# A change to a kernel

A Trainium2 kernel in Tile. Each change is traced through the code before it is run; then its result is given, and at the end why.

## The inputs

From the reference program:

~~~python
D_MODEL = 1024
BATCH = 1
SEQ = 256
DEPTH = 2
GRID_W = 64
CTX_LEN = 256
N_MIXERS = 2
RET_HEADS = 4
RET_QK_DIM = D_MODEL // RET_HEADS
RET_V_DIM = 2 * D_MODEL // RET_HEADS
RET_CHUNK = 128
NAT_HEAD_DIM = 32
NAT_HEADS = D_MODEL // NAT_HEAD_DIM
NAT_WIN_ROWS = 8
NAT_WIN_COLS = 16
MLP_HIDDEN = 4 * D_MODEL
ROPE_BASE = 10000.0
LN_EPS = 1e-5
DN_ALPHA = (2.0 * DEPTH) ** 0.25
DN_BETA = (8.0 * DEPTH) ** -0.25
N_RET_LAYERS = (DEPTH + 1) // 2
N_NAT_LAYERS = DEPTH // 2
kernel_name = 'hybrid_retention_natten_dit'
_drawn_inputs = setup_inputs
def setup_inputs(seed: int = 0) -> dict:
    key = jax.random.key(seed)
    ks = jax.random.split(key, 17)
    f32 = jnp.float32
    def nrm(k, shape, scale):
        return jax.random.normal(k, shape, f32) * scale
    qk_w = RET_HEADS * RET_QK_DIM
    v_w = RET_HEADS * RET_V_DIM
    base_decay = jnp.log(-jnp.log(1.0 - 2.0 ** (-5.0 - jnp.arange(RET_HEADS, dtype=f32))))
    return {
        'x': nrm(ks[0], (BATCH, SEQ, D_MODEL), 1.0),
        'c': nrm(ks[1], (BATCH, D_MODEL), 1.0),
        'ctx': nrm(ks[2], (BATCH, CTX_LEN, D_MODEL), 1.0),
        'c_ctx': nrm(ks[3], (D_MODEL,), 1.0),
        'ada_w': nrm(ks[4], (DEPTH, D_MODEL, 6 * D_MODEL), 0.5 * D_MODEL ** -0.5),
        'ada_b': nrm(ks[5], (DEPTH, 6 * D_MODEL), 0.02),
        'ret_w_in': nrm(ks[6], (N_RET_LAYERS, D_MODEL, 2 * qk_w + 2 * v_w), D_MODEL ** -0.5),
        'ret_w_o': nrm(ks[7], (N_RET_LAYERS, v_w, D_MODEL), DN_BETA * v_w ** -0.5),
        'ret_decay': base_decay + nrm(ks[8], (N_RET_LAYERS, 2, RET_HEADS), 0.1),
        'nat_w_in': nrm(ks[9], (N_NAT_LAYERS, D_MODEL, 3 * D_MODEL), D_MODEL ** -0.5),
        'nat_w_o': nrm(ks[10], (N_NAT_LAYERS, D_MODEL, D_MODEL), DN_BETA * D_MODEL ** -0.5),
        'nat_rpb': nrm(ks[11], (N_NAT_LAYERS, NAT_HEADS, 2 * NAT_WIN_ROWS - 1, 2 * NAT_WIN_COLS - 1), 0.1),
        'mlp_w1': nrm(ks[12], (DEPTH, D_MODEL, MLP_HIDDEN), D_MODEL ** -0.5),
        'mlp_w2': nrm(ks[13], (DEPTH, MLP_HIDDEN, D_MODEL), DN_BETA * MLP_HIDDEN ** -0.5),
        'ln_g': 1.0 + nrm(ks[14], (DEPTH, 2, D_MODEL), 0.02),
        'ln_b': nrm(ks[15], (DEPTH, 2, D_MODEL), 0.02),
    }
def setup_inputs(seed=0):
    import zlib
    import numpy as np
    out = dict(_drawn_inputs(seed))
    spreads = {}
    factors = {'ada_b': 3.274, 'nat_rpb': 64.0}
    for name, (base, spread) in spreads.items():
        noise = np.random.default_rng([zlib.crc32(name.encode()), seed]).standard_normal(out[name].shape)
        drawn = base * np.exp(spread * noise) if base else spread * noise
        out[name] = jnp.asarray(drawn.astype(out[name].dtype))
    for name, factor in factors.items():
        out[name] = (out[name] * factor).astype(out[name].dtype)
    return out
~~~

## The kernel

This version passes the check below. Parts that the changes do not touch are left out, as marked.

~~~python
import math
from contextlib import ExitStack
import numpy as np
import concourse.bass as bass
import concourse.tile as tile
from concourse import mybir
from concourse._compat import with_exitstack
F32 = mybir.dt.float32
F32R = mybir.dt.float32r
AF = mybir.ActivationFunctionType
ALU = mybir.AluOpType
PSUM = bass.MemoryType.PSUM
DRAM = bass.MemoryType.DRAM
P = 128
D = 1024
KC = D // P
NT = 512
NLAT = 256
GRID_W = 64
RH = 4
DK = 256
DV = 512
# ... lines 23 to 26 left out
ALPHA = (2.0 * 2) ** 0.25
# ... lines 28 to 30 left out
def make_consts():
    f = np.float32
    parts = []
    def add(name, a):
# ... lines 35 to 45 left out
    row = np.arange(NLAT // GRID_W).astype(f)
    col = np.arange(GRID_W).astype(f)
    inv2 = inv[p % 64]
    for nm, ax in (("row", row), ("col", col)):
# ... lines 50 to 60 left out
        self.tc, self.engine, self.on = tc, engine, on
# ... lines 62 to 97 left out
):
    nc = tc.nc
    pe, act, dve, pool, sp = (
# ... lines 101 to 105 left out
    smp = ec(tc.tile_pool(name="smp", bufs=4))
    cpool = ec(tc.tile_pool(name="cpool", bufs=1))
    rawp = ec(tc.tile_pool(name="rawp", bufs=4))
# ... lines 109 to 112 left out
    dram = ec(tc.tile_pool(name="dram", bufs=1, space=DRAM))
# ... lines 114 to 117 left out
    def nm(s):
        uid[0] += 1
        return f"{s}_{uid[0]}"
    def bank(s="ps"):
        return psp.tile([P, 512], F32, tag="ps", name=nm(s))
    def slot(i, shape, dt, s):
        return arena.tile(shape, dt, tag=f"s{i}", name=nm(s))
    def scr(s, dt=F32):
        return scp.tile([P, 512], dt, tag="scr", name=nm(s))
    def tsl(t):
        return slice(t * P, (t + 1) * P)
    def split(raw_ap, hi_ap, lo_ap, eng=None):
        act.copy(out=hi_ap, in_=raw_ap)
        (eng or dve).tensor_sub(out=lo_ap, in0=raw_ap, in1=hi_ap.bitcast(F32))
# ... lines 132 to 140 left out
    for h in range(RH):
# ... lines 142 to 144 left out
        for u in range(2):
            w_rows(WI, 512 * u, 512, D + h * DK, DK)
        if h:
            for u in range(4):
                w_rows(WI, 256 * u, 256, 2 * D + h * DV, DV)
        for u in range(4):
            w_rows(WI, 256 * u, 256, 4 * D + h * DV, DV)
        for half in range(2):
# ... lines 153 to 157 left out
    for hf in range(2):
        for fp in range(8):
            spec_w1(0, hf * 2048 + fp * 256)
        for half in range(2):
# ... lines 162 to 167 left out
    def spec_nv(half):
        for u in range(4):
            w_rows(NW, 256 * u, 256, 2 * D + half * 512, 512)
    for kind, i in (
        ("q", 0), ("k", 0), ("q", 1), ("v", 0), ("k", 1), ("k", 2), ("q", 2), ("v", 1), ("q", 3), ("k", 3)
    ):
        if kind == "v":
            spec_nv(i)
        else:
            spec_nq(D if kind == "k" else 0, i)
    for us_ in ((0, 1), (2, 3)):
        for half in range(2):
            for u in us_:
                w_rows(NWO, u * 256, 256, half * 512, 512)
    for fp in range(16):
        spec_w1(1, fp * 256)
# ... lines 184 to 186 left out
    for u in range(16):
        for half in range(2):
            if (u, half) == (10, 0):
                scratch_units.add(len(specs))
# ... lines 191 to 196 left out
    def fetch(n, in_scratch=False, at=None):
        for src, k, ncol in specs[len(units) : len(units) + max(n, 0)]:
            raw = rawp.tile([P, k, ncol], F32, tag="raw", name=nm("raw"))
            sp.dma_start(out=raw[:], in_=src.rearrange("(k p) n -> p k n", p=P))
            if in_scratch or len(units) in scratch_units:
                hi, lo = Rows([scr("hi", F32R) for _ in range(k)]), Rows([scr("lo", F32R) for _ in range(k)])
                for i in range(k):
                    act.copy(out=hi[:, i, :], in_=raw[:, i, :])
                    pending.append((lo[:, i, :], raw[:, i, :], hi[:, i, :]))
                units.append((hi, lo))
                continue
            if at is None:
                hi = hip.tile([P, k, ncol], F32R, tag="hi", name=nm("hi"))
                lo = lop.tile([P, k, ncol], F32R, tag="lo", name=nm("lo"))
# ... lines 211 to 213 left out
            act.copy(out=hi[:], in_=raw[:])
            pending.append((lo[:], raw[:], hi[:]))
            units.append((hi, lo))
    def lows(n=100, eng=None):
        for lo, raw, hi in pending[:n]:
            (eng or dve).tensor_sub(out=lo, in0=raw, in1=hi.bitcast(F32))
        del pending[:n]
    def take(n, ahead=WB, open_=0):
        first = taken[0]
        while len(units) < min(first + max(n, ahead), len(specs)):
            fetch(1)
            lows()
        taken[0] = first + n
        assert len(units) - len(pending) >= first + n - open_
        return units[first : first + n]
# ... lines 229 to 231 left out
    crow = scr("crow")[:, :P]
    brow0 = scr("brow0")[:, :P]
    sp.dma_start(out=crow[0:8, :], in_=c.rearrange("a (k p) -> (a k) p", p=P))
    act.dma_start(out=crow[8:16, :], in_=c_ctx.rearrange("(k p) -> k p", p=P))
    act.dma_start(out=cst0[:], in_=consts[:, 0:NC0])
    act.dma_start(out=brow0[0:16, :], in_=ada_b[0][0 : 2 * D].rearrange("(r p) -> r p", p=P))
    def cv(name, p0=0, p1=P):
        o, w = CONST_COLS[name]
        if o < NC0:
            return cst0[p0:p1, o : o + w]
        return cst1[p0:p1, o - NC0 : o - NC0 + w]
    ident = cv("ident")
    lnT = cpool.tile([P, 2, 2, 2, KC], F32, tag="lnT", name="lnT")
    cT = cpool.tile([P, KC, 16, 2], F32, tag="cT", name="cT")
# ... lines 246 to 250 left out
    def first_columns():
        pc = bank("pc")
        pe.transpose(pc[:, 0:16], crow[0:16, :], ident[0:16, 0:16])
        act.activation(out=scol[:].rearrange("p a k -> p (a k)"), in_=pc[:, 0:16], func=AF.Silu)
        for t in range(2):
            dve.tensor_copy(
                out=cT[:, :, :, t], in_=scol[:, t, :].unsqueeze(2).broadcast_to([P, KC, 16])
            )
    def first_biases():
        pc = bank("pc")
# ... lines 261 to 263 left out
    def ln_rows():
        rows = scr("rows")[:, :P]
        sp.dma_start(out=rows[0:32, :], in_=ln_g.rearrange("l i (k p) -> (l i k) p", p=P))
        sp.dma_start(out=rows[32:64, :], in_=ln_b.rearrange("l i (k p) -> (l i k) p", p=P))
        for i, (l, w) in enumerate(COLUMNS):
            sp.dma_start(
                out=rows[64 + 16 * i : 80 + 16 * i, :],
                in_=ada_b[l][3 * w * D : (3 * w + 2) * D].rearrange("(r p) -> r p", p=P),
            )
        return rows
    def ln_columns(rows):
        pc = bank("pc")
        pe.transpose(pc[:, 0:112], rows[0:112, :], ident[0:112, 0:112])
        dve.tensor_copy(out=lnT[:].rearrange("p a b c k -> p (a b c k)"), in_=pc[:, 0:64])
        ab = pc[:, 64:112].rearrange("p (i s k) -> p i s k", i=3, s=2)
        for a in range(2):
            dve.tensor_scalar_add(out=acol[:, :, a], in0=ab[:, :, a], scalar1=float(a))
        lsc = scr("lsc")
        pool.tensor_scalar_mul(out=lsc[0:64, :P], in0=rows[0:64, :], scalar1=ALPHA)
        pool.dma_start(out=lns[:], in_=lsc[0:64, :P])
    still = scr("still", F32R)
# ... lines 285 to 293 left out
    RR = [cpool.tile([P, 2, D], F32, tag=f"R{t}", name=f"R{t}") for t in range(2)]
    R = [RR[t // 2][:, t % 2, :] for t in range(4)]
# ... lines 296 to 300 left out
    def outside():
        neg = scr("neg")
# ... lines 303 to 305 left out
        far = scr("far")
        pool.memset(far[:], BIG)
        dst = rpb_rows[:].rearrange("q (a h) b d c -> (q a) (h b d c)", a=2)
        for i in range(NH * NRR * GRID_W // 1024):
            sp.dma_start(out=dst[:, 512 * i : 512 * i + 512], in_=far[:])
# ... lines 311 to 319 left out
    grow = {}
    for l in range(2):
        for w in range(2):
            grow[l, w] = dram.tile([2, D], F32, tag=f"grow{l}{w}", name=f"grow{l}{w}")
    def ada_load(l, k, offs):
        raw = rawp.tile([P, 2, 512], F32, tag="raw", name=nm("rawa"))
        w_ap = ada_w[l]
        sp.dma_start(
            out=raw[:],
            in_=bass.AP(
                w_ap.tensor,
                w_ap.offset + k * P * 6 * D + offs[0],
                [[6 * D, P], [offs[1] - offs[0], 2], [1, 512]],
# ... lines 333 to 363 stand in the diff
            axis=mybir.AxisListType.X, op=ALU.add, apply_transpose=True,
        )
    def ada_columns(l, w, red, c0, nt):
        pr = bank("pada")
        for j in range(4):
            pe.matmul(
                pr[32 * j : 32 * j + 32, 0 : 8 * nt],
# ... lines 371 to 374 left out
                tile_position=(0, 32 * j),
            )
        dve.tensor_add(
            out=mods[l, w][:, :, c0 : c0 + 4, :],
            in0=(
                pr[:, 0:16].rearrange("p (t s k) -> p s k t", t=2, s=2)
                if nt == 2
                else pr[:, 0:8].rearrange("p (s k) -> p s k", s=2).unsqueeze(3).broadcast_to([P, 2, 4, 2])
# ... lines 383 to 385 left out
    def ada_gate(l, w, red, nt):
        tmp = scr("gate")[0:32, :]
        bias, tot, row = tmp[:, 0:32], tmp[:, 64 : 64 + 32 * nt], tmp[:, 128 : 128 + 32 * nt]
        g = (3 * w + 2) * D
        pool.dma_start(out=bias, in_=ada_b[l][g : g + D].rearrange("(b i) -> b i", i=32))
        pr = bank("pada")
        pe.matmul(
            pr[0:32, 0 : 32 * nt], lhsT=cv("fold"), rhs=red[:, :nt].rearrange("p t b -> p (t b)"),
            start=True, stop=True, tile_position=(0, 0),
        )
        dve.transpose(out=tot, in_=pr[0:32, 0 : 32 * nt])
        dve.tensor_add(
            out=row.rearrange("p (t i) -> p t i", t=nt), in0=tot.rearrange("p (t i) -> p t i", t=nt),
            in1=bias.unsqueeze(1).broadcast_to([32, nt, 32]),
        )
        for t in range(nt):
# ... lines 402 to 411 stand in the diff
        sp.dma_start(out=raw[:], in_=w_ap.rearrange("(k p) n -> p k n", p=P))
        return raw
    def weigh(acc, raw, t, k, first):
        col = scol[:, t, k : k + 1]
        if first:
            dve.tensor_scalar_mul(out=acc, in0=raw, scalar1=col)
        else:
            dve.scalar_tensor_tensor(out=acc, in0=raw, scalar=col, in1=acc, op0=ALU.mult, op1=ALU.add)
    due = []
    def flush():
        while due:
            due.pop(0)()
# ... lines 424 to 460 stand in the diff
                        weigh(spare(t), raw[:, kk, :], t, 2 * (n % 4) + kk, n % 4 == 0 and kk == 0)
                dve.on = False
                if n % 4 == 3:
                    yield
                    for t in range(nt):
                        folded(red, spare(t), t, 512 * (n // 4), 512)
            else:
# ... lines 468 to 474 stand in the diff
                    for t in range(nt):
                        folded(red, acc[:, t], t, 0, D)
            if n == KC - 1:
                if part < 2:
                    due.append(lambda a=(l, w, red, 4 * part, nt): ada_columns(*a))
                else:
                    due.append(lambda a=(l, w, red, nt): ada_gate(*a))
# ... lines 482 to 488 stand in the diff
                flush()
                bg_done[0] += 1
                next(bgs, None)
    def bg_until(n):
        while bg_done[0] < n:
            bg()
    def load_gate(l, w, nt=2, eng=nc.scalar):
        G = cpool.tile([P, 2, D], F32, tag="G", name=nm("G"))
        gt = grow[l, w]
        for t in range(nt):
            eng.dma_start(out=G[:, t, :], in_=gt[t : t + 1, :].broadcast_to([P, D]))
        return G
# ... lines 501 to 504 left out
    def mod_pt(src, half):
        pt = bank("pt")
# ... lines 507 to 509 left out
    def mod_aff(pt, half, t, A, B, on_act=None, halves=False):
        tmp = scr("aff")
        for i in range(4):
# ... lines 513 to 518 left out
            if not (half if on_act is None else on_act):
                dve.tensor_scalar(out=o, in0=x_, scalar1=a, scalar2=b, op0=ALU.mult, op1=ALU.add)
# ... lines 521 to 523 left out
    def mod_split(tmp, half, t, eng, halves=False):
        ks = slice(4 * half, 4 * half + 4)
        if halves:
# ... lines 527 to 530 left out
            split(tmp[:].rearrange("p (k b r) -> p k b r", k=4, b=2), hi, lo, eng)
            return
        split(tmp[:].rearrange("p (k t) -> p k t", k=4), hTh[:, ks, tsl(t)], hTl[:, ks, tsl(t)], eng)
    def mod_high(tmp, half, t):
        ks = slice(4 * half, 4 * half + 4)
        raw, hi, lo = tmp[:].rearrange("p (k t) -> p k t", k=4), hTh[:, ks, tsl(t)], hTl[:, ks, tsl(t)]
        act.copy(out=hi, in_=raw)
        return lambda: dve.tensor_sub(out=lo, in0=raw, in1=hi.bitcast(F32))
    def modulate(src, t, A, B):
        pts = [mod_pt(src, half) for half in range(2)]
        for half in range(2):
            tmp = mod_aff(pts[half], half, t, A, B)
            mod_split(tmp, half, t, pool if t % 2 == 0 else dve)
    def fold(l_ln, i_ln, l, w):
        flush()
        AB = smp.tile([P, 2, KC, 2], F32, tag="AB", name=nm("AB"), bufs=1)
# ... lines 547 to 553 left out
    def ln_tiles(gb, l, i, scaled=True):
        for a in range(2):
# ... lines 556 to 560 left out
            sp.dma_start(out=gb[:, a, :], in_=src.broadcast_to([P, D]))
    def rstd_of(mv, eng=pool):
        r = smp.tile([P, 1], F32, tag="rstd", name=nm("rstd"))
        eng.tensor_scalar_add(out=r[:], in0=mv[:, 1:2], scalar1=EPS)
# ... lines 565 to 567 left out
    def stat(t, half):
        if half == 0:
            stats[t] = smp.tile([P, 2, 6], F32, tag="st", name=nm("st"))
        dve.bn_stats(out=stats[t][:, half, :], in_=R[t][:, half * 512 : (half + 1) * 512])
    def moments(t):
        mv = smp.tile([P, 2], F32, tag="mv", name=nm("mv"))
        dve.bn_aggr(out=mv[:], in_=stats[t][:])
        return mv, rstd_of(mv, dve)
    def shift_of(mv, r):
        nmr = smp.tile([P, 1], F32, tag="nmr", name=nm("nmr"))
        dve.tensor_scalar(
            out=nmr[:], in0=mv[:, 0:1], scalar1=r[:], scalar2=-1.0, op0=ALU.mult, op1=ALU.mult
        )
        return nmr
    def normalize(t, xn):
        mv, r = moments(t)
        act.activation(out=xn, in_=R[t], func=AF.Identity, scale=r[:], bias=shift_of(mv, r)[:])
    def center(t, half, mv, r, xn, shift=None):
        sl = slice(half * 512, (half + 1) * 512)
        if shift is None:
            dve.tensor_scalar(
                out=xn[:, sl], in0=R[t][:, sl], scalar1=mv[:, 0:1], scalar2=r[:],
                op0=ALU.subtract, op1=ALU.mult,
            )
        else:
            act.activation(out=xn[:, sl], in_=R[t][:, sl], func=AF.Identity, scale=r[:], bias=shift[:])
    def residual(t, xn, gb, eng=None):
        if eng:
            eng.tensor_mul(out=R[t], in0=xn, in1=gb[:, 0, :])
            eng.tensor_add(out=R[t], in0=R[t], in1=gb[:, 1, :])
            return
        pool.on = True
        pool.tensor_mul(out=R[t], in0=xn, in1=gb[:, 0, :])
        pool.tensor_add(out=R[t], in0=R[t], in1=gb[:, 1, :])
        pool.on = False
    def gated(ps, t, half, G):
        tmp = scr("acc")
        dve.tensor_mul(out=tmp[:], in0=ps[:], in1=G[:, t // 2, half * 512 : (half + 1) * 512])
        return tmp
    def add_to(t, half, tmp, eng):
        sl = slice(half * 512, (half + 1) * 512)
        eng.tensor_add(out=R[t][:, sl], in0=R[t][:, sl], in1=tmp[:])
    def accumulate(ps, t, half, G, fast=False):
        add_to(t, half, gated(ps, t, half, G), dve if fast else pool)
    S_TH, S_TL, S_VH, S_VL, S_GS, S_SH, S_SL, S_T0, S_T1 = range(9)
    pq = [bank("pq") for _ in range(2)]
    AQ = (S_GS, S_SH, S_SL, S_VH)
    adas, ws = {}, {}
    def chunk_ada(k):
        raw = slot(AQ[k % 4], [P, 2, KC, P], F32, "rawq")
        for i in range(2):
            w_ap = ada_w[0][:, i * D + P * k : i * D + P * k + P]
            sp.dma_start(out=raw[:, i], in_=w_ap.rearrange("(k p) n -> p k n", p=P))
        adas[k] = lambda i, kk: raw[:, i, kk, :]
    def chunk_x(k):
        cols = tsl(k)
        for a, src in enumerate((x, ctx_in)):
            sp.dma_start(out=RR[a][:, :, cols], in_=src[0][:, cols].rearrange("(t p) c -> p t c", p=P))
    class Weights:
        Q, V = slice(0, DK), slice(DK, DK + DV)
        def __init__(self, k):
            self.raw = rawp.tile([P, DK + DV], F32, tag="raw", name=nm("raw"))
            for cols, c0 in ((self.Q, 0), (self.V, 2 * D)):
                n = cols.stop - cols.start
                sp.dma_start(out=self.raw[:, cols], in_=WI[P * k : P * k + P, c0 : c0 + n])
        def high(self, cols=slice(0, DK + DV)):
            if cols.start == 0:
                self.hi = hip.tile([P, DK + DV], F32R, tag="hi", name=nm("hi"))
            act.copy(out=self.hi[:, cols], in_=self.raw[:, cols])
        def low(self, cols=slice(0, DK + DV)):
            if cols.start == 0:
                self.lo = lop.tile([P, DK + DV], F32R, tag="lo", name=nm("lo"))
            dve.tensor_sub(out=self.lo[:, cols], in0=self.raw[:, cols], in1=self.hi[:, cols].bitcast(F32))
# ... lines 641 to 652 left out
    def strip_tables(dt):
        act.activation(out=lgn[:, 0], in_=lgn[:, 0], func=AF.Exp)
        pool.tensor_scalar_mul(out=lgn[:, 0], in0=lgn[:, 0], scalar1=-1.0)
        pool.tensor_scalar(
            out=lgn[:, 1], in0=lgn[:, 0], scalar1=256.0, scalar2=-math.log(16.0), op0=ALU.mult, op1=ALU.add
# ... lines 658 to 660 left out
        for i, op, by in ((2, ALU.min, -1.0), (3, ALU.is_equal, 1.0 / 16.0)):
            pool.tensor_scalar(
                out=dt[:, i], in0=dt[:, 0], scalar1=0.0, scalar2=by, op0=op, op1=ALU.mult
            )
        return lgn, lgm, dt
    def make_strip(h, lgn, lgm, dt):
        e = [scr("e")[:, :384] for _ in range(4)]
# ... lines 668 to 674 left out
        dve.scalar_tensor_tensor(
            out=e[0], in0=e[0], scalar=1.0 / 16.0, in1=e[1], op0=ALU.mult, op1=ALU.mult
# ... lines 677 to 680 left out
    def chunk_sums(k, i):
        if k not in prs:
            prs[k] = bank("pada")
        for kk in range(KC):
            j = kk % 4
            pe.matmul(
                prs[k][32 * j : 32 * j + 32, tsl(i)],
                lhsT=cT[:, kk, :, :].rearrange("p a t -> p (a t)"),
# ... lines 689 to 691 left out
                tile_position=(0, 32 * j),
            )
    def chunk_row(k, cols=slice(0, 2 * P)):
        if cols.start == 0:
            rows[k] = smp.tile([P, 256], F32, tag="row", name=nm("row"), bufs=1)
# ... lines 697 to 709 left out
    def chunk_turn(k):
        pts[k] = bank("pt")[:, 0:256], prs[k][:, 256:512]
        for t in range(4):
            pe.transpose(pts[k][t // 2][:, tsl(t % 2)], R[t][:, tsl(k)], ident)
    def modulated(e, out_ap, pt, k, a):
        sc, sh = mods[0, 0][:, 1, k, a : a + 1], mods[0, 0][:, 0, k, a : a + 1]
        if e is act:
            act.activation(out=out_ap, in_=pt, func=AF.Identity, scale=sc, bias=sh)
        else:
            dve.tensor_scalar(out=out_ap, in0=pt, scalar1=sc, scalar2=sh, op0=ALU.mult, op1=ALU.add)
    def chunk_modulate(k, between=lambda: None):
        tmp = scr("aff")
# ... lines 722 to 747 left out
    for e in (act, dve, pe):
        e.on = True
# ... lines 750 to 766 left out
    pv = [bank("pv") for _ in range(4)]
# ... lines 768 to 770 left out
    for k in range(KC):
        if k == 0:
            dt = slot(S_VL, [P, 4, 384], F32, "dt")
            sp.dma_start(out=dt[:, 0], in_=dist)
        if k == 3:
            sp.dma_start(out=cst1[:], in_=consts[:, NC0:])
# ... lines 777 to 804 left out
    act.on = dve.on = False
    pe.on = sp.on = False
    cosr = cv("cosrow").unsqueeze(2).broadcast_to([P, 4, 64])
    cosc = cv("coscol").unsqueeze(1).broadcast_to([P, 4, 64])
    def sin_ap(dc, p0, p1):
        if dc == 0:
            return cv("sinrow", p0, p1).unsqueeze(2).broadcast_to([64, 4, 64])
        return cv("sincol", p0, p1).unsqueeze(1).broadcast_to([64, 4, 64])
    def rotate(pb, th, tl, keep=False):
        for dc in range(2):
            ps = pb[dc]
            lat = ps[:, :NLAT].rearrange("p (r c) -> p r c", r=4)
            t12 = scr("t12")
            t1 = t12[:, :NLAT].rearrange("p (r c) -> p r c", r=4)
            t2 = t12[:, NLAT:].rearrange("p (r c) -> p r c", r=4)
            act.copy(out=th[:, dc, NLAT:], in_=ps[:, NLAT:])
            dve.tensor_mul(out=t1, in0=lat, in1=cosr if dc == 0 else cosc)
            dve.tensor_mul(out=t2[0:64], in0=lat[64:128], in1=sin_ap(dc, 64, 128))
            dve.tensor_mul(out=t2[64:128], in0=lat[0:64], in1=sin_ap(dc, 0, 64))
            dve.tensor_sub(out=tl[:, dc, NLAT:], in0=ps[:, NLAT:], in1=th[:, dc, NLAT:].bitcast(F32))
            dve.tensor_add(out=t12[:, :NLAT], in0=t12[:, :NLAT], in1=t12[:, NLAT:])
# ... lines 826 to 832 stand in the diff
            for dc in range(2):
# ... lines 834 to 850 stand in the diff
            qkh = slot(S_TH, [P, 4, NT], F32R, "qkh")
            qkl = slot(S_TL, [P, 4, NT], F32R, "qkl")
            vh = slot(S_VH, [P, 4, DV], F32R, "vh")
# ... lines 854 to 868 stand in the diff
            pv = [bank("pv") for _ in range(4)]
            for u in range(4):
                ((wh, wl),) = take(1)
                for t in range(4):
# ... lines 873 to 878 stand in the diff
        gs = slot(S_GS, [P, 4, DV], F32, "gs")
        gu = take(4)
        def gates(ts, between=()):
            pgs = [bank("pg") for _ in ts]
            for k in range(KC):
# ... lines 884 to 892 stand in the diff
        def gate(t):
            return gates((t,))[0]
        def masked_scores():
            hi = slot(S_SH, [P, 3 * 512], F32R, "sh")
            lo = slot(S_SL, [P, 3 * 512], F32R, "sl")
            res = []
            o = 0
            for sc in range(4):
                w = NT if sc >= 2 else NLAT
                pS = bank("pS")
# ... lines 903 to 911 left out
                tmp = scr("sm")
# ... lines 913 to 921 left out
                res.append((hi[:, o : o + w], lo[:, o : o + w]))
                o += w
            return res
        if h == 0:
            pg = gate(0)
# ... lines 927 to 933 stand in the diff
            S = masked_scores()
            for t in range(2):
                pg = gate(t)
                act.activation(out=gs[:, t, :], in_=pg[:], func=AF.Silu)
                bg()
        ons = []
        for t in range(4):
            po = bank("po")
            scs = list(range(4)) if t < 2 else [2, 3]
# ... lines 943 to 945 left out
            bs = smp.tile([P, 6], F32, tag="st", name=nm("bs"))
            dve.bn_stats(out=bs[:], in_=po[:])
            mv = smp.tile([P, 2], F32, tag="mv", name=nm("mv"))
            dve.bn_aggr(out=mv[:], in_=bs[:])
            r = rstd_of(mv)
            on = scr("on")[:] if t < 2 else gs[:, t, :]
            dve.tensor_scalar(
                out=on, in0=po[:], scalar1=mv[:, 0:1], scalar2=r[:], op0=ALU.subtract, op1=ALU.mult
            )
# ... lines 955 to 962 stand in the diff
        def to_oT(t):
            pT = bank("pT")
            for i in range(4):
                pe.transpose(pT[:, tsl(i)], gs[:, t, tsl(i)], ident)
            pv_ = pT[:].rearrange("p (k t) -> p k t", k=4)
            act.copy(out=oh[:, :, tsl(t)], in_=pv_)
            pinned, dve.on = dve.on, True
            dve.tensor_sub(out=ol[:, :, tsl(t)], in0=pv_, in1=oh[:, :, tsl(t)].bitcast(F32))
            dve.on = pinned
        between = {4: lambda: to_oT(0), 5: lambda: to_oT(1)}
        for t, pg in zip((2, 3), gates((2, 3), between)):
# ... lines 974 to 982 stand in the diff
                wh, wl = us[k // 2]
# ... lines 984 to 990 stand in the diff
                for t in range(4):
                    tok(t, half, us)
                    if half == 0 and t < 2:
                        to_oT(t + 2)
# ... lines 995 to 1001 stand in the diff
            ln_tiles(gb, 0, 0)
            A, B = fold(0, 0, 0, 1)
            xns = []
            for i in range(2):
                xn2 = slot((S_VH, S_GS)[i], [P, 2, D], F32, "xn")
                xns += [xn2[:, 0, :], xn2[:, 1, :]]
            def proj(t, half):
                return gated(tok_mm(t, half, wus[half]), t, half, G1)
            def white(t, shift, r):
                act.activation(out=xns[t], in_=R[t], func=AF.Identity, scale=r[:], bias=shift[:])
# ... lines 1012 to 1016 left out
            for e in ORDER:
                e.on = True
# ... lines 1019 to 1028 left out
            p0 = turn(0)
# ... lines 1030 to 1033 left out
            f0 = affine(0, p0)
# ... lines 1035 to 1039 left out
            p1 = turn(1)
            add_to(2, 1, tmp, dve)
            stat(2, 0)
            f1 = affine(1, p1)
# ... lines 1044 to 1055 left out
    def squared(ps, sl):
        w = sl.stop - sl.start
        r = scr("r")
        act.activation(out=r[:, :w], in_=ps[:, sl], func=AF.Relu)
        dve.scalar_tensor_tensor(
            out=r[:, :w], in0=ps[:, sl], scalar=0.0, in1=r[:, :w], op0=ALU.max, op1=ALU.mult
# ... lines 1062 to 1067 left out
    def mm1(us, sl, pb, ks=range(KC), at=0):
        for i in range(2):
            for k in ks:
                wh, wl = us[k // 4]
# ... lines 1072 to 1075 left out
    def ctx_mm1(us, pb):
        for i in range(2):
            for k in (4, 5, 6, 7, 0, 1, 2, 3):
                pe.matmul(
                    pb[i][:, CTX], lhsT=us[k // 4][0][:, k % 4, tsl(i)], rhs=hTh[:, k, CTX],
                    start=k == 4, stop=False,
                )
        for i in range(2):
            for k in (4, 5, 6, 7, 0, 1, 2, 3):
                wh, wl = (w[:, k % 4, tsl(i)] for w in us[k // 4])
                pe.matmul(pb[i][:, CTX], lhsT=wl, rhs=hTh[:, k, CTX], start=False, stop=False)
                pe.matmul(pb[i][:, CTX], lhsT=wh, rhs=hTl[:, k, CTX], start=False, stop=k == 3)
    G2 = None
    for hf in range(2):
        hid = []
        def hslot(fp):
            return slot(HS[fp], [P, 2, 2, NT], F32R, "hid")
# ... lines 1093 to 1095 left out
        if hf == 0:
            us = take(2, 2, 1)
            pbs = [[bank("p1") for _ in range(2)] for _ in range(2)]
            hts = [hslot(fp) for fp in range(2)]
            mm1(us, LAT, pbs[0], range(0, 4))
# ... lines 1101 to 1107 left out
            mm1(us, LAT, pbs[0], range(4, KC))
            lows(1)
            low21()
            us += take(2, 2)
            mm1(us[2:4], LAT, pbs[1], range(0, 4))
            p3 = turn(3)
            mm1(us[2:4], LAT, pbs[1], range(4, KC))
# ... lines 1115 to 1122 left out
                split(r0[i], hts[0][:, i, 0, LAT], hts[0][:, i, 1, LAT])
            evac1(pbs[1], LAT, hts[1])
            for e in ORDER[1:]:
                e.on = False
            for fp in range(2):
                ctx_mm1(us[2 * fp : 2 * fp + 2], pbs[fp])
# ... lines 1129 to 1135 stand in the diff
            us = take(2)
            mm1(us, ALL, pb)
            pe.on = False
            dve.on = hf == 0
            evac1(pb, ALL, ht)
            if hf == 0 and fp < 6:
                residual(fp - 2, xns[fp - 2], gb, dve)
# ... lines 1143 to 1154 stand in the diff
            def mm2(t, u, un):
                wh, wl = un
                for kk in range(2):
                    k = 2 * u + kk
                    ht = hid[u]
                    mm3(
                        pb[t][:], (ht[:, kk, 0, tsl(t)], ht[:, kk, 1, tsl(t)]), (wh[:, kk, :], wl[:, kk, :]),
                        k == 0, k == 15,
                    )
            nheld = 4 if last else 0
            for u in range(8 - nheld):
                (un,) = take(1)
# ... lines 1167 to 1177 stand in the diff
            xns = []
            for i in range(2):
                xn2 = slot(HS[i], [P, 2, D], F32, "xn")
                xns += [xn2[:, 0, :], xn2[:, 1, :]]
            def affine(t, pts):
                return [mod_aff(pts[half], half, t, A, B, halves=t < 2) for half in range(2)]
            def turn(t):
                return [mod_pt(xns[t], half) for half in range(2)]
            def settle(t):
                add_to(t, 1, gated(pb[t], t, 1, G2), dve)
# ... lines 1188 to 1196 left out
            for e in ORDER:
                e.on = True
# ... lines 1199 to 1237 left out
    def q_mm(p, u):
        if u == 0:
            qus[p] = take(2, 0), [bank("pn") for _ in range(2)]
        us, pbs = qus[p]
        wh, wl = us[u]
# ... lines 1243 to 1249 left out
    def q_evac(p):
        for i, pb in enumerate(qus[p][1]):
            q = q_of(2 * p + i)
            act.mul(out=q[:, 0], in_=pb[:, :NLAT], mul=QS)
            dve.scalar_tensor_tensor(
                out=q[:, 1], in0=pb[:, :NLAT], scalar=QS, in1=q[:, 0].bitcast(F32),
                op0=ALU.mult, op1=ALU.subtract,
# ... lines 1257 to 1262 left out
    def k_mm(g, a=0, b=NT):
# ... lines 1264 to 1266 left out
        pb = bank("pn")
# ... lines 1268 to 1272 left out
    def k_evac(pb, g, a=0, b=NT):
        kT = kTs[g // 2][:, g % 2]
        act.copy(out=kT[:, 0, a:b], in_=pb[:, a:b])
# ... lines 1276 to 1279 left out
    def vtile(kc, half):
        if half == 0:
            return v0[:, kc, :]
        return R[2 + kc // 2][:, (kc % 2) * 512 : (kc % 2 + 1) * 512]
    vu = [None]
    def v_part(half, t):
        if t == 0:
            vu[0] = take(4, 0)
        ps = bank("pnv")
# ... lines 1289 to 1291 left out
        act.copy(out=vtile(t, half), in_=ps[:])
# ... lines 1293 to 1309 left out
    def bias_ap(n, j):
        tile_, o, zo = bias_at(n, j)
        base = tile_[:, o : o + 256]
        return bass.AP(base.tensor, base.offset, [list(base.ap[0]), [zo - o, 2], [1, 256]])
    sums, rrs, Es, pts, pss = {}, {}, {}, {}, {}
    def scores(n):
        g, qt = n // 2, n % 2
        pss[n] = [bank("pqk") for _ in range(4)]
        q, k = q_of(g), kTs[g // 2][:, g % 2]
        for i, (a, b) in enumerate(((0, 0), (0, 1), (1, 0))):
            for j in range(4):
                js = slice(32 * j, 32 * j + 32)
                pe.matmul(
                    pss[n][j][:], lhsT=q[js, a, tsl(qt)], rhs=k[js, b, :], start=(i == 0), stop=(i == 2),
                    tile_position=(32 * j, 0),
                )
    def soften(n):
        mn = smp.tile([P, 4], F32, tag="mn", name=nm("mn"), bufs=3)
        sm = sums[n] = smp.tile([P, 4], F32, tag="sums", name=nm("sums"), bufs=3)
        for j in range(4):
            s = Es[n, j] = scr("s")
            dve.tensor_tensor_reduce(
# ... lines 1332 to 1336 left out
                op0=ALU.add,
# ... lines 1338 to 1346 left out
    def invert(n):
        rr = rrs[n] = smp.tile([P, 4, HD], F32, tag="rr", name=nm("rr"), bufs=1)
# ... lines 1349 to 1364 left out
    def flip(n, sums_too=True):
        for j in range(4):
            pp = bank("ppt")
# ... lines 1368 to 1373 left out
            (dve.tensor_copy if j % 2 else act.copy)(
# ... lines 1375 to 1382 left out
    def turned(n):
        rts[n] = smp.tile([P, P], F32, tag="rt", name=nm("rt"), bufs=2)
        act.copy(out=rts[n][:], in_=av_half(n)[:, P:])
    def attend(n):
# ... lines 1387 to 1390 left out
        for i, kc in enumerate((qt, 2, 3)):
            for j in range(4):
                pe.matmul(
# ... lines 1394 to 1398 left out
                    tile_position=(0, 32 * j),
# ... lines 1400 to 1410 left out
    def rest_mm(half):
        pr = bank("pnv")
        sels = scr("sel")
        for qt in range(2):
# ... lines 1415 to 1420 left out
            for j in range(4):
                pe.matmul(
                    pr[32 * j : 32 * j + 32, tsl(qt)], lhsT=sel, rhs=v[:, j], start=True, stop=True,
                    tile_position=(0, 32 * j),
# ... lines 1425 to 1438 left out
    def mmo(ps, t, ks, us, cols=slice(0, 512), start=True, stop=True, k0=None):
# ... lines 1440 to 1448 left out
    def wo_first(half, t, parts=(slice(0, 512),)):
# ... lines 1450 to 1464 left out
    for half in range(2):
# ... lines 1466 to 1474 left out
    for half in range(2):
# ... lines 1476 to 1484 left out
    G1 = cpool.tile([P, 2, D], F32, tag="G", name=nm("G"))
# ... lines 1486 to 1552 left out
    for n, (early, late, last, before, after) in enumerate(STEPS):
# ... lines 1554 to 1588 left out
    us = take(2, 0)
# ... lines 1590 to 1592 left out
    A, B = fold(1, 0, 1, 1)
    x0, x1 = xn2[:, 0, :], xn2[:, 1, :]
    st1 = small(smp, 24, "st1", name="st1", bufs=1).rearrange("p (q s) -> p q s", q=4)
    def wo_last(t, half, cols=slice(0, 512)):
        ps = wops[half, t, cols.start] if half else bank("pnw")
# ... lines 1598 to 1601 left out
        ps = wops[half, t, 0]
# ... lines 1603 to 1623 left out
    pool.on = True
    ps = bank("pnw")
# ... lines 1626 to 1649 left out
    def affine_half(pts, half, t, on_act, eng=dve):
# ... lines 1651 to 1654 left out
        act.copy(out=hi, in_=av_)
        return lambda: eng.tensor_sub(out=lo, in0=av_, in1=hi.bitcast(F32))
    def direct(pts, t):
        hi, lo = hTh[:, :, toks(t)], hTl[:, :, toks(t)]
        tmps = [scr("aff") for _ in range(2)]
        def part(on_act, half, out_of):
# ... lines 1661 to 1668 left out
        for half in range(2):
# ... lines 1670 to 1677 left out
    def tok_part(ps, t, f2, a, b, ks=range(KC), start=False, stop=False):
# ... lines 1679 to 1697 left out
        act.copy(out=hi, in_=src)
# ... lines 1699 to 1701 left out
    ps = [wo_last(1, 1, cols) for cols in HALVES]
# ... lines 1703 to 1759 left out
    G2 = load_gate(1, 1, 1)
    HS1 = [N_Q, N_V, N_B, N_P0, N_P1, N_OH, N_OL, N_K1]
    hid = [ht]
    for f4 in range(1, 8):
        ht = slot(HS1[f4], [P, 4, 2, NLAT], F32R, "hid1")
        for f2 in range(2):
            opening = f4 == 1 and f2 == 0
            us = take(2, 0, 2) if opening else take(2)
# ... lines 1768 to 1784 left out
        dve.on = False
# ... lines 1786 to 1788 left out
    def mm2b(t, half, u, un, only=None):
        wh, wl = un
        for i, (ps, cols) in enumerate(parts[t, half]):
# ... lines 1792 to 1805 left out
        for half in range(2):
# ... lines 1807 to 1814 left out
        e.on = True
# ... lines 1816 to 1821 left out
        ps = parts[1, q // 2][q % 2][0][:, quarter(q % 2)]
# ... lines 1823 to 1841 left out
    for half in range(2):
# ... lines 1843 to 1847 left out
    for half in range(2):
        last_norm(0, 0, half, *m0)
    for half in range(2):
# ... lines 1851 to 1854 left out
        sp.dma_start(out=out[0, tsl(0), sl], in_=xn)
# ... lines 1856 to 1867 left out
        for half in range(2):
# ... lines 1869 to 1894 left out
~~~

## The check

Each version is built for the chip and then run in the instruction-level simulator with its race detector on. The run must end, and the outputs must be finite and agree with the reference within bounds. A version can fail by a data race, a semaphore race, a deadlock, NaN or inf, wrong values, a read of memory that it has not written, or a refusal by the build. The simulator fills memory that was never written with NaN and refuses most reads of bytes that still belong to an earlier tile. Tile gives a tile its slot at its first write; tiles of one tag take their slots in the order in which the code first writes them, while other ready work may be reordered; a deadlock over slots is found when the kernel is built.

## Change 1, to the kernel above

~~~diff
--- before.py
+++ after.py
@@ -333,31 +333,6 @@
             ),
         )
         return raw
-    def ada_bias(l, offs, nb):
-        brow = scr("brow")
-        ab = ada_b[l]
-        for i in range(2):
-            sp.dma_start(
-                out=brow[64 * i : 64 * i + 64, :nb],
-                in_=bass.AP(ab.tensor, ab.offset + offs[i], [[nb, 2], [0, 32], [1, nb]]),
-            )
-        return brow
-    def ada_mm(pr, k, nb, rhs):
-        lhsT = cT[:, k, :, :].rearrange("p a t -> p (a t)")
-        for j in range(4):
-            pe.matmul(
-                pr[32 * j : 32 * j + 32, 0:nb],
-                lhsT=lhsT,
-                rhs=rhs(j),
-                start=(k == 0),
-                stop=(k == KC - 1),
-                tile_position=(0, 32 * j),
-            )
-    def ada_row(pr, brow, nb, p0=0, p1=P, row=None):
-        if row is None:
-            row = smp.tile([P, 256], F32, tag="row", name=nm("row"), bufs=1)
-        dve.tensor_add(out=row[p0:p1, :nb], in0=pr[p0:p1, 0:nb], in1=brow[p0:p1, :nb])
-        return row
     def folded(red, acc, t, c0, n):
         dve.tensor_reduce(
             out=red[:, t, c0 // 32 : (c0 + n) // 32], in_=acc.rearrange("p (b i) -> p b i", i=32),
@@ -402,10 +377,9 @@
             pool.dma_start(
                 out=grow[l, w][t].rearrange("(b i) -> b i", i=32), in_=row[:, 32 * t : 32 * t + 32]
             )
-    def on_pe(l, w, part):
-        return (l, w, part) == (0, 0, 2)
+    EARLY = (0, 0, 2), (0, 1, 0), (0, 1, 1)
     def bg_load(l, w, part, offs, n):
-        if l == 1 or w == 0:
+        if (l, w, part) not in EARLY:
             return ada_load(l, n, offs)
         raw = rawp.tile([P, 2, 512], F32, tag="raw", name=nm("rawa"))
         w_ap = ada_w[l][256 * (n % 4) : 256 * (n % 4) + 256, offs[n // 4] : offs[n // 4] + 512]
@@ -424,37 +398,25 @@
     def bg_stream():
         plan = []
         for l, w, part in (
-            [(0, 0, 2), (0, 1, 0), (0, 1, 1), (0, 1, 2)]
-            + [(1, 0, 0), (1, 0, 1), (1, 0, 2), (1, 1, 0), (1, 1, 1), (1, 1, 2)]
+            list(EARLY)
+            + [(0, 1, 2), (1, 0, 0), (1, 0, 1), (1, 0, 2), (1, 1, 0), (1, 1, 1), (1, 1, 2)]
         ):
             sh, sc, g = 3 * w * D, (3 * w + 1) * D, (3 * w + 2) * D
             offs = (sh + 512 * part, sc + 512 * part) if part < 2 else (g, g + 512)
             for n in range(KC):
                 plan.append((l, w, part, offs, n))
-        nxt = bg_load(*plan[0])
-        yield
+        nxt = None
         for step, (l, w, part, offs, n) in enumerate(plan):
-            raw = nxt
-            if step + 1 < len(plan):
+            if nxt is None:
+                nxt = bg_load(l, w, part, offs, n)
+                yield
+            raw, nxt = nxt, None
+            if step + 1 < len(plan) and step + 1 != len(EARLY) * KC:
                 nxt = bg_load(*plan[step + 1])
             nt = 2 if l == 0 or (w == 0 and part < 2) else 1
-            if on_pe(l, w, part):
-                if n == 0:
-                    pr = bank("pada")
-                if n == KC - 2:
-                    brow = ada_bias(l, offs, 256)
-                ada_mm(pr, n, 256, lambda j: raw[:, j // 2, (j % 2) * 256 : (j % 2 + 1) * 256])
-                if n == KC - 1:
-                    row = ada_row(pr, brow, 256)
-                    for t in range(2):
-                        pool.dma_start(
-                            out=grow[l, w][t].rearrange("(j c) -> j c", j=4), in_=row[t:P:32, :]
-                        )
-                yield
-                continue
             if n == 0:
                 red = smp.tile([P, 2, 32], F32, tag="red", name=nm("red"), bufs=2)
-            if l == 0:
+            if (l, w, part) in EARLY:
                 dve.on = True
                 for kk in range(2):
                     for t in range(nt):
@@ -468,7 +430,7 @@
                 if n == 0:
                     acc = slot(S_VL, [P, 2, D], F32, "acc")
                 for t in range(nt):
-                    dve.on = n == 0 and (w, part) == (0, 0)
+                    dve.on = n == 0 and l == 0
                     weigh(acc[:, t], raw[:].rearrange("p a n -> p (a n)"), t, n, n == 0)
                     dve.on = False
                 if n == KC - 1:
@@ -482,7 +444,7 @@
             yield
     bgs = bg_stream()
     bg_done = [0]
-    bg_max = [39]
+    bg_max = [31]
     def bg(n=1):
         for _ in range(n):
             if bg_done[0] < bg_max[0]:
@@ -826,7 +788,7 @@
             act.on = keep and dc == 1
             split(t12[:, :NLAT], th[:, dc, :NLAT], tl[:, dc, :NLAT])
             act.on = False
-    def proj_T(th, tl, first=False):
+    def proj_T(th, tl):
         pb = [bank("pq") for _ in range(2)]
         for u in range(2):
             ((wh, wl),) = take(1)
@@ -834,17 +796,17 @@
                 for kk in range(4):
                     k = 4 * u + kk
                     mm3(pb[dc][:], (wh[:, kk, tsl(dc)], wl[:, kk, tsl(dc)]), hs(k, 0, NT), k == 0, k == KC - 1)
-            if first:
-                bg(2)
         rotate(pb, th, tl)
     def evac_v(pv, vh, vl):
         for t in range(4):
             act.copy(out=vh[:, t, :], in_=pv[t][:])
             dve.tensor_sub(out=vl[:, t, :], in0=pv[t][:], in1=vh[:, t, :].bitcast(F32))
-    G1s = [None]
-    def first_gate():
-        if G1s[0] is None and bg_done[0] >= 9:
-            G1s[0] = load_gate(0, 0, eng=nc.gpsimd)
+    def residual_in(t):
+        raw = rawp.tile([P, D], F32, tag="raw", name=nm("rawx"))
+        sp.dma_start(out=raw[:], in_=(x, ctx_in)[t // 2][0][tsl(t % 2), :])
+        pool.tensor_mul(out=R[t], in0=R[t], in1=G1[:, t // 2, :])
+        act.mul(out=raw[:], in_=raw[:], mul=ALPHA)
+        pool.tensor_add(out=R[t], in0=R[t], in1=raw[:])
     for h in range(RH):
         last = h == RH - 1
         if h == 0:
@@ -854,15 +816,17 @@
             vl = slot(S_VL, [P, 4, DV], F32R, "vl")
             rotate(pq, qkh[:, 0:2], qkl[:, 0:2], True)
             evac_v(pv, vh, vl)
-            act.on = True
-            for a in range(2):
-                act.mul(out=RR[a][:], in_=RR[a][:], mul=ALPHA)
-            act.on = False
-            proj_T(qkh[:, 2:4], qkl[:, 2:4], True)
+            proj_T(qkh[:, 2:4], qkl[:, 2:4])
         else:
             qkh = slot(S_TH, [P, 4, NT], F32R, "qkh")
             qkl = slot(S_TL, [P, 4, NT], F32R, "qkl")
+            if h == 2:
+                G1 = load_gate(0, 0, eng=nc.gpsimd)
+            if last:
+                residual_in(0)
             proj_T(qkh[:, 0:2], qkl[:, 0:2])
+            if last:
+                residual_in(1)
             proj_T(qkh[:, 2:4], qkl[:, 2:4])
             vh = slot(S_VH, [P, 4, DV], F32R, "vh")
             vl = slot(S_VL, [P, 4, DV], F32R, "vl")
@@ -873,6 +837,8 @@
                     for kk in range(2):
                         k = 2 * u + kk
                         mm3(pv[t][:], hs(k, t * P, (t + 1) * P), (wh[:, kk, :], wl[:, kk, :]), k == 0, k == KC - 1)
+                if last and u % 2 == 0:
+                    residual_in(2 + u // 2)
                 bg()
             evac_v(pv, vh, vl)
         qh, ql, kh, kl = qkh[:, 0:2], qkl[:, 0:2], qkh[:, 2:4], qkl[:, 2:4]
@@ -884,9 +850,6 @@
                 wh, wl = gu[k // 2]
                 for t, pg in zip(ts, pgs):
                     mm3(pg[:], hs(k, t * P, (t + 1) * P), (wh[:, k % 2, :], wl[:, k % 2, :]), k == 0, k == KC - 1)
-                if h == 0 and k == 3 and len(ts) == 1:
-                    bg(2)
-                    first_gate()
                 if k in between:
                     between[k]()
             return pgs
@@ -927,7 +890,6 @@
             act.activation(out=gs[:, 0, :], in_=pg[:], func=AF.Silu)
             S = masked_scores()
             bg()
-            first_gate()
             pg = gate(1)
             act.activation(out=gs[:, 1, :], in_=pg[:], func=AF.Silu)
         else:
@@ -955,8 +917,6 @@
             if t < 2:
                 pool.tensor_mul(out=gs[:, t, :], in0=on, in1=gs[:, t, :])
             if h == 0 and t == 0:
-                bg_until(9)
-                first_gate()
                 bg()
         oh = slot(S_TH, [P, 4, NT], F32R, "oh")
         ol = slot(S_TL, [P, 4, NT], F32R, "ol")
@@ -974,9 +934,6 @@
             sg = scr("sg")
             act.activation(out=sg[:], in_=pg[:], func=AF.Silu)
             pool.tensor_mul(out=gs[:, t, :], in0=sg[:], in1=gs[:, t, :])
-        bg_until(9)
-        first_gate()
-        G1 = G1s[0]
         def tok_mm(t, half, us):
             pw = bank("pw")
             for k in range(4):
@@ -984,7 +941,12 @@
                 mm3(pw[:], (oh[:, k, tsl(t)], ol[:, k, tsl(t)]), (wh[:, k % 2, :], wl[:, k % 2, :]), k == 0, k == 3)
             return pw
         def tok(t, half, us):
-            accumulate(tok_mm(t, half, us), t, half, G1)
+            ps = tok_mm(t, half, us)
+            o = R[t][:, half * 512 : (half + 1) * 512]
+            if h == 0:
+                act.copy(out=o, in_=ps[:])
+            else:
+                dve.tensor_add(out=o, in0=ps[:], in1=o)
         if not last:
             for half in range(2):
                 us = take(2)
@@ -995,7 +957,7 @@
                     if t % 2 == 1:
                         bg()
         else:
-            bg_until(39)
+            bg_until(31)
             wus = take(4)
             wus = (wus[:2], wus[2:])
             gb = slot(S_VL, [P, 2, D], F32, "gb")
@@ -1129,7 +1091,7 @@
                 evac1(pbs[fp], CTX, hts[fp])
             hid += hts
             outside()
-        bg_max[0] = 87
+        bg_max[0] = 88
         for fp in range(len(hid), 8):
             ht = hslot(fp)
             pb = [bank("p1") for _ in range(2)]
@@ -1143,12 +1105,12 @@
             dve.on = False
             hid.append(ht)
             if hf:
-                bg(2 + fp % 2)
+                bg(3 if fp > 1 else 2)
+            elif fp > 4:
+                bg(3 if fp > 5 else 1)
             if hf == 0 and fp < 6:
                 for q in range(16 * (fp - 2), 16 * (fp - 1)):
                     shifted_biases(q)
-        if G2 is None:
-            G2 = load_gate(0, 1)
         for half in range(2):
             last = hf == 1 and half == 1
             pb = [bank("p2") for _ in range(4)]
@@ -1167,11 +1129,13 @@
                 for t in range(4):
                     mm2(t, u, un)
                 bg()
+                if G2 is None and u == 3:
+                    G2 = load_gate(0, 1)
             if not last:
                 for t in range(4):
                     accumulate(pb[t], t, half, G2)
                 continue
-            bg_until(87)
+            bg_until(88)
             held = take(4)
             gb = slot(S_VL, [P, 2, D], F32, "gb")
             ln_tiles(gb, 0, 1)
~~~

### Trace

1. Hunks, in order.
 - `ada_bias`, `ada_mm`, `ada_row` and `on_pe` go; they used a `ps` bank, a `row` tile and a `brow` scratch.
 - `EARLY` names three parts; `bg_load` and the weigh branch test it. Touches `rawp`, `spare(t)`, `red`.
 - `bg_stream` loads lazily and skips one prefetch; the gate (0,1,2) moves to the `acc` path on tag `s{S_VL}`.
 - `bg_max` is 31, later 88; `bg_until` 31 and 88.
 - `first_gate` goes; `residual_in` is new (`raw` tag, `R[t]`, `G1`). G1 loads at `h == 2`.
 - The early `RR` scaling goes; `tok` writes raw sums into `R`.
 - The MLP `bg` calls are redistributed; `G2` loads inside `mm2`'s loop at `u == 3`.

2. Does the yield count equal the new constants? The first `bg` makes the load and yields: 1. Each EARLY part has 8 final yields plus one extra at n = 3 and one at n = 7: 10. Three give 30, so 31. At step 23, `step + 1 != len(EARLY) * KC` is 24 != 24, false, so `nxt` stays None. Call 32 enters step 24, loads, yields. Seven parts of 8 follow: 32 + 56 = 88. The generator ends exactly at the cap.

3. Is the gate row `grow[0, 0]` written in the trace before `load_gate(0, 0)` reads it? Part (0,0,2) appends its `ada_gate` to `due` in call 11; call 12 starts with `flush()`. Head 0 makes one call before `gate(1)`, one at `t == 0` of the output loop, and four in the projection loop (`t % 2 == 1`, two halves): 6. Head 1 makes 4 in the V loop (10), then `for t in range(2)` gives 11 and 12. So `ada_gate` is emitted in head 1 at t = 1, and head 1's projection brings 16. G1 is loaded at the start of head 2, after that. `grow` is a DRAM tile, so the read follows the tracked write by a dependency rather than by queue position; this matters because the Trainium skill says DMAs on one queue do not order a read after a write.

4. Are the other two early parts done in time? Head 2 adds 10: 26. Head 3 adds 4 in the V loop (30) and one more (31), after which `bg` is capped. `bg_until(31)` then does nothing. The last `ada_columns`, for (0,1,1), is in `due` after call 31; `fold(0, 0, 0, 1)` begins with `flush()` before using `mods[0, 1]`. In time.

5. Is the gate computed correctly on the new path? For part 2, `offs = (g, g + 512)`. `bg_load` reads rows `256 * (n % 4)`, 256 of them, columns `offs[n // 4]` for 512: viewed as [128, 2, 512]. At n = 0 the scalars are columns k = 0 and 1; at n = 3, k = 6 and 7; at n = 4 `first` is true again and the second 512 columns begin. `folded` puts n//4 = 0 in `red` blocks 0..15 and n//4 = 1 in 16..31. `ada_gate` folds 32 × 32 per t, nt = 2, and adds the bias at (3w+2)D = 2D = g. All 1024 gate values are covered.

6. May `spare(t)` be written as early as the new path does? Its definition is left out. In the old code, `bg_until(9)` at head 0, t = 0 is followed by `bg()`, call 10, whose step 8 weighs into `spare(t)`. The new second call stands at that same place and does step 0's weigh. The old last use was by call 39, before `fold`; the new is by call 31. The window is no wider at either end. `red` has two buffers, and part 0's is read in call 12, before part 2 takes its slot in call 22.

7. Is `R` right? Formerly `R = ALPHA * x + sum(G1 * head)`. Now head 0 copies `ps` into all of `R[t]` (two halves of 512), and heads 1 and 2 add. The x held in `R` was last read by the transposes in `chunk_turn`; the copy's write-after-read is tracked. In head 3, `residual_in` multiplies by `G1[:, t // 2, :]` and adds ALPHA times x or ctx; `proj` adds gated head 3. Calls: 0 and 1 around the first `proj_T`, then `2 + u // 2` for u = 0 and 2, giving 2 and 3. Each tile once. Rows `tsl(t % 2)` match `"(t p) c -> p t c"`. Same result up to rounding.

8. Operands. `tok`'s add has one PSUM input and one SBUF input, on the Vector engine, within the Trainium skill's PSUM rule of at most one tensor input from PSUM. `residual_in` gives GpSimd only SBUF operands. Its raw tile is 1024 × 4 = 4096 bytes, the same as `[P, 2, 512]`, so the `raw` slots do not grow.

9. Can the four `raw` slots deadlock? A `residual_in` raw frees when its pool add ends, needing `R[t]` from head 2 and G1, both from earlier code whose weights were taken earlier. Weight raws free through `act.copy` and `lows()`. The prefetched `nxt` frees at the next `bg`, which needs nothing later than itself. A residual raw never waits on a later weight, so no cycle forms.

10. Does `acc` collide with `gb` on `S_VL`? `gb` is read by `residual(fp - 2, ...)` for fp 2 to 5. At fp = 5 `bg(1)` is call 32, only a load. At fp = 6 call 33 takes `acc`; its first write comes after the fourth residual. Across hf = 1 the old code already kept `acc` on this tag beside eight `hid` tiles, so HS cannot hold it. The next `gb` is taken after `bg_until(88)`, after the last `acc` fold.

11. Later counts: hf 0 gives 1 + 3 + 3 = 7 (38), mm2 16 (54); hf 1 gives 2 + 2 + 6 × 3 = 22 (76), then 8 and 4: 88. The (0,1,2) part ends in call 40; `ada_gate` is flushed in call 41, mm2's u = 2; u = 3 is call 42, then `load_gate(0, 1)`. G2 exists before `accumulate(..., G2)`. Its `G` slot was last read by head 3's `gated`, in earlier code. On PSUM, the `pada` bank asks for one beside four `p2` banks and is released by a transpose; its inputs come from earlier DVE work.

12. Do removed names survive? Printed uses of `first_gate`, `G1s`, `on_pe`, `ada_mm` and `first=` all go. The body of `chunk_row` is partly left out and is not guessed at; it makes its own `row` tile. The closures reach `G1` only from head 2 on: `tok` in heads 0 to 2 does not name it.

13. Weighing: every count closes exactly, and the reordered gating is algebraically equal. The riskiest new access is the G1 load of `grow[0, 0]`, closed by the flush in call 12 against 16 calls before head 2. The residue of risk lies in left-out lines and slot scheduling. The forecast is a pass.

Verdict before the run: it passes the check (chance of passing: 84 in 100).

### Result

The version passed the check.

## Why change 1 passed

A near version was refused by the build:

~~~text
ValueError: I-2876: Engine Pool is invalid for TensorScalarPtr instruction. Must be DVE. A scalar_tensor_tensor runs only on the Vector engine (DVE), and the compiler refuses the program. Use nc.vector.scalar_tensor_tensor
  line 1855, in kernel: kernel_body(tc, *args)
  line 825, in kernel_body: residual_in(0)
  line 808, in residual_in: pool.scalar_tensor_tensor(out=R[t], in0=raw[:], scalar=ALPHA, in1=R[t], op0=ALU.mult, op1=ALU.add)
  line 65, in call: r = f(*args, **kwargs)
~~~

From that version to this one:

~~~diff
--- before.py
+++ after.py
@@ -806,5 +806,6 @@
         sp.dma_start(out=raw[:], in_=(x, ctx_in)[t // 2][0][tsl(t % 2), :])
         pool.tensor_mul(out=R[t], in0=R[t], in1=G1[:, t // 2, :])
-        pool.scalar_tensor_tensor(out=R[t], in0=raw[:], scalar=ALPHA, in1=R[t], op0=ALU.mult, op1=ALU.add)
+        act.mul(out=raw[:], in_=raw[:], mul=ALPHA)
+        pool.tensor_add(out=R[t], in0=R[t], in1=raw[:])
     for h in range(RH):
         last = h == RH - 1
~~~

The easiest place to break was the refill of `R` in head 3. Heads 0 to 2 now leave bare sums in `R[t]`, so `residual_in` must multiply by G1 and add ALPHA times the input, each tile once. It reloads the input into `raw`, runs `pool.tensor_mul`, then `act.mul(out=raw[:], in_=raw[:], mul=ALPHA)`, then `pool.tensor_add`.

The near version fused the last two as `pool.scalar_tensor_tensor(...)`. The build refused it: "Engine Pool is invalid for TensorScalarPtr instruction. Must be DVE". The message names that very line, reached from `residual_in(0)`. The deciding rule comes from the message. The pair `act.mul` and `pool.tensor_add` computes the same sum with legal instructions, and Tile tracks the write of `raw` before its read.

The gate must also exist before `G1 = load_gate(0, 0, eng=nc.gpsimd)` at `h == 2`. Six `bg` calls fall in head 0; head 1 adds four in its V loop and two after its gates, so call 12's `flush()` emits `ada_gate` in head 1. The load then follows the tracked write of `grow[0, 0]`. What the chip would do with the refused instruction was not run.

The trace in hindsight. The forecast was right. Steps 2, 3, 7 and 8 carried it: 31 and 88 calls, the gate row emitted in call 12 of 16 before head 2, the sum rebuilt in head 3, and legal operand memories. Two details are false. In step 6, call 22 only makes part 2's `red` tile: its slot comes at its first write, the `folded` in call 26, still after the read in call 12. In step 9, the `nxt` loaded in an EARLY step with n = 3 or n = 7 is consumed two `bg` calls later, because of the extra yield, not at the next one, except at the third part's n = 7, where nothing is prefetched. Step 8 tested only where GpSimd's operands lie, never whether GpSimd may run the instruction, which is what the near version broke. Step 10 inferred from the old kernel that the unprinted `HS` leaves `S_VL` free, and step 6 argued around the unprinted `spare`. The pass settles both doubts for the simulator, and with them the slot deadlock asked about in step 9.

To carry over. When a change moves a fused multiply-add onto another engine, check that the engine may run that instruction at all, not only that it can reach the operands: `scalar_tensor_tensor` is for the Vector engine alone.
